# A change to a kernel

A Trainium2 kernel in raw Bass. Each change is traced through the code before it is run; then its result is given, and at the end why.

## The inputs

From the reference program:

~~~python
D_MODEL = 1024
BATCH = 1
SEQ = 1024
DEPTH = 1
HEAD_DIM = 64
N_HEADS_A = 8
N_HEADS_B = 8
N_KV_B = 2
GQA_GROUP = N_HEADS_B // N_KV_B
D_A = N_HEADS_A * HEAD_DIM
D_B = N_HEADS_B * HEAD_DIM
D_KV_B = N_KV_B * HEAD_DIM
D_MIX = D_A + D_B
SPLITS = (D_A, 2 * D_A, 3 * D_A, 4 * D_A, 4 * D_A + D_B, 4 * D_A + D_B + D_KV_B, 4 * D_A + D_B + 2 * D_KV_B)
D_IN = 4 * D_A + 2 * D_B + 2 * D_KV_B
DIL_PATTERNS = ((128, 1), (512, 4), (2048, 16))
BLOCK = 128
GRID_W = 64
ROPE_THETA = 10000.0
N_BUCKETS = 32
MAX_DISTANCE = 1024
PLE_DIM = 256
EPS = 1e-6
NEG_INF = -1e30
kernel_name = "hybrid_dilated_gqa2drope_encoder_layer"
_drawn_inputs = setup_inputs
def setup_inputs(seed: int = 0) -> dict:
    key = jax.random.key(seed)
    ks = jax.random.split(key, 13)
    f32 = jnp.float32
    x = jax.random.normal(ks[0], (BATCH, SEQ, D_MODEL), f32)
    p = jax.random.normal(ks[1], (DEPTH, BATCH, SEQ, PLE_DIM), f32)
    ln_g = 1.0 + 0.02 * jax.random.normal(ks[2], (DEPTH, D_MODEL), f32)
    w_in = jax.random.normal(ks[3], (DEPTH, D_MODEL, D_IN), f32) * D_MODEL ** -0.5
    qn_a = 1.0 + 0.02 * jax.random.normal(ks[4], (DEPTH, HEAD_DIM), f32)
    kn_a = 1.0 + 0.02 * jax.random.normal(ks[5], (DEPTH, HEAD_DIM), f32)
    qn_b = 1.0 + 0.02 * jax.random.normal(ks[6], (DEPTH, HEAD_DIM), f32)
    kn_b = 1.0 + 0.02 * jax.random.normal(ks[7], (DEPTH, HEAD_DIM), f32)
    w_out = jax.random.normal(ks[8], (DEPTH, D_MIX, D_MODEL), f32) * D_MIX ** -0.5
    w_ple = jax.random.normal(ks[9], (DEPTH, PLE_DIM, D_MODEL), f32) * PLE_DIM ** -0.5
    w_pgate = jax.random.normal(ks[10], (DEPTH, D_MODEL, D_MODEL), f32) * D_MODEL ** -0.5
    rel_bias = 0.5 * jax.random.normal(ks[11], (N_BUCKETS, N_HEADS_A), f32)
    return {"x": x, "p": p, "ln_g": ln_g, "w_in": w_in, "qn_a": qn_a, "kn_a": kn_a,
            "qn_b": qn_b, "kn_b": kn_b, "w_out": w_out, "w_ple": w_ple,
            "w_pgate": w_pgate, "rel_bias": rel_bias}
def setup_inputs(seed=0):
    import zlib
    import numpy as np
    out = dict(_drawn_inputs(seed))
    spreads = {}
    factors = {'ln_g': 8.0,
     'qn_a': 8.0,
     'kn_a': 8.0,
     'qn_b': 8.0,
     'kn_b': 8.0,
     'rel_bias': 2.916,
     'p': 3.567,
     'w_ple': 3.582,
     'w_pgate': 5.101}
    for name, (base, spread) in spreads.items():
        noise = np.random.default_rng([zlib.crc32(name.encode()), seed]).standard_normal(out[name].shape)
        drawn = base * np.exp(spread * noise) if base else spread * noise
        out[name] = __import__('jax').numpy.asarray(drawn.astype(out[name].dtype))
    for name, factor in factors.items():
        out[name] = (out[name] * factor).astype(out[name].dtype)
    return out
~~~

## The kernel

This version passes the check below. Parts that the changes do not touch are left out, as marked.

~~~python
import math
from contextlib import ExitStack
import concourse.bass as bass
import numpy as np
from concourse import mybir
F32 = mybir.dt.float32
F32R = mybir.dt.float32r
ACT = mybir.ActivationFunctionType
ALU = mybir.AluOpType
AX = mybir.AxisListType
P = 128
SEQ = 1024
D_MODEL = 1024
HD = 64
MT = SEQ // P
KT = D_MODEL // P
N_BUCKETS, MAX_DISTANCE = 32, 1024
DIL_PATTERNS = ((128, 1), (512, 4), (2048, 16))
GRID_W = 64
EPS = 1e-6
MASKED = 1e30
CHUNKS = [("qb", 2048, 512), ("kvb", 2560, 256), ("qa", 0, 512), ("ka", 512, 512),
          ("va", 1024, 512), ("ga", 1536, 512), ("gb", 2816, 512)]
NC = len(CHUNKS)
STRIPS = 1024
RING = 10
STAGES = 4
SLOT = {"qb": 0, "kvb": 8, "qa": 12, "ka": 20}
N_SLOTS = 28
NB, NA = 8, 8
NH = NB + NA
NGB = 2 * NB
NG = NGB + NA
FIRST_GROUP = [2 * j if j < NB else j + NB for j in range(NH)]
HEAD = [g // 2 if g < NGB else g - NB for g in range(NG)]
KVV = [j // 4 if j < NB else j - 6 for j in range(NH)]
NEWKV = [j == 0 or KVV[j] != KVV[j - 1] for j in range(NH)]
KV_FIRST = {KVV[j]: j for j in reversed(range(NH))}
KV_LAST = {KVV[j]: j for j in range(NH)}
UB = 4 * NGB
UA = 16
RES = 4
SPAN = 256
HALO = 64
VW = 2 * HD + 2
NORMS = NGB + 2 * NA
def t_lag(g):
    return 10 if g < NGB else 14
def back_slot(g, h):
    if g < NGB:
        return 8 * g + 22
    return 8 * g + h + (29 if g < NG - 1 else 25)
LAST_SLOT = back_slot(NG - 1, 1) + 1
def units_before(g):
    return 4 * g if g <= NGB else UB + UA * (g - NGB)
def scores_before(g):
    return 4 * g if g <= NGB else UB + 8 * (g - NGB)
def scores_of_head(j):
    return scores_before(FIRST_GROUP[j] + (2 if j < NB else 1))
def q_slot(j):
    return SLOT["qb"] + j if j < NB else SLOT["qa"] + j - NB
def k_slot(v):
    return SLOT["kvb"] + v if v < 2 else SLOT["ka"] + v - 2
def slot_of(tau, extra=0):
    for g in range(NG):
        i = tau - 8 * g - t_lag(g) - extra
        if 0 <= i < 8:
            return g, i
    return None
def key_range(m):
    return (HALO if m == 0 else 0), (SPAN - HALO if m == MT - 1 else SPAN)
def hybrid_layer(nc, x, p, ln_g, w_in, qn_a, kn_a, qn_b, kn_b, w_out, w_ple, w_pgate, rel_bias,
                 ident_c, perm_c, onehot_c, mask_c, cos_c, sin_c, out):
    ctx = ExitStack()
    with ctx:
        def alloc(stack, name, shape, dt=F32):
            return stack.enter_context(nc.sbuf_tensor(name, shape, dt))
        def sem(name):
            return ctx.enter_context(nc.semaphore(name))
        heads_d = nc.dram_tensor("heads_scratch", (N_SLOTS, P, MT * HD), F32, kind="Internal").ap()
        v_t = nc.dram_tensor("v_scratch", (NA, SEQ, 2 * HD), F32, kind="Internal")
        strip_t = nc.dram_tensor("strip_scratch", (NA, STRIPS), F32, kind="Internal")
        strip_d = strip_t.ap()
        least_t = nc.dram_tensor("least_scratch", (2, 2, SEQ), F32, kind="Internal")
        ident = alloc(ctx, "ident", [P, P])
        ring = alloc(ctx, "w_ring", [P, RING, 2, 512], F32R)
        stage = alloc(ctx, "w_stage", [P, STAGES, 512])
        gates = alloc(ctx, "gates", [P, MT, 1024])
        small = alloc(ctx, "small", [P, 64])
        gT = small[:, 0:8]
        negmax = small[:, 8:12]
        rden = small[:, 16:24].rearrange("p (b i) -> p b i", b=2)
        rstd = small[:, 24:32]
        den = small[:, 40:56].rearrange("p (g u) -> p g u", g=4)
        with ExitStack() as st:
# ... lines 96 to 98 left out
            sq = alloc(st, "sq", [P, 2, 512])
            sig = alloc(st, "sig", [P, 2, 512])
            gains = alloc(st, "gains", [P, 4, HD])
            ss = alloc(st, "ss", [P, 2, 8, MT])
        tables = rope[:, 0:2048].rearrange("p (t m d) -> p t m d", t=8, m=MT)
        rope_tmp = rope[:, 2048:4096].rearrange("p (t h m d) -> p t h m d", t=2, h=4, m=MT)
        va_lo = rope[:, :].rearrange("p (h m d) -> p h m d", h=8, m=MT)
        rawf = raw[:, :, :, :, :].rearrange("p b h m d -> p (b h m d)")
        xst = rawf[:, 0:4096].rearrange("p (b n) -> p b n", b=4)
        onehot = rawf[0:32, 4096:4096 + STRIPS]
        strip_s = rawf[0:8, 6144:6144 + STRIPS]
        relb = small[0:32, 32:40]
        cs = sq[:, :, :].rearrange("p b n -> p (b n)")[:, 0:512].rearrange("p (t m d) -> p t m d", t=2, m=MT)
        with ExitStack() as st:
            probs = alloc(st, "probs", [P, 2, 4, SEQ])
            PT = alloc(st, "PT", [P, 3, 2, 512], F32R)
            OT = alloc(st, "OT", [P, 2, 512])
# ... lines 116 to 118 left out
            QT = alloc(st, "QT", [P, 2, SEQ], F32R)
            KTs = alloc(st, "KTs", [P, 2, 2, SEQ], F32R)
            VB = alloc(st, "VB", [P, 2, MT, 2, HD], F32R)
# ... lines 122 to 134 left out
            xadd = alloc(st, "xadd", [P, 4, 512])
            et = alloc(st, "et", [P, 4, 512])
            ot = alloc(st, "ot", [P, 4, 512])
        ps = ctx.enter_context(nc.psum_tensor("ps", [P, 8, 512], F32))
        consts_in = sem("consts_in")
        mask_in = sem("mask_in")
        x_in = [sem(f"x_in{i}") for i in range(4)]
        tables_in = sem("tables_in")
        w_in_s = [sem(f"w_in_s{i}") for i in range(STAGES)]
        w_hi = sem("w_hi")
        w_split = sem("w_split")
        w_used = sem("w_used")
        x_sum = sem("x_sum")
        x_var = sem("x_var")
        x_std = sem("x_std")
        x_rstd = sem("x_rstd")
        xt_ready = sem("xt_ready")
        xt_hi = sem("xt_hi")
        xt_lo = sem("xt_lo")
        strip_mm = sem("strip_mm")
        strip_add = sem("strip_add")
# ... lines 156 to 159 left out
        evac_act = sem("evac_act")
# ... lines 161 to 166 left out
        spilled = [sem(f"spilled{c}") for c in range(5)]
# ... lines 168 to 171 left out
        v_low = sem("v_low")
# ... lines 173 to 203 left out
        slices = []
        for _, c0, n in CHUNKS:
# ... lines 206 to 211 left out
        S_OUT, S_FIN = NC * KT, (NC + 2) * KT
        NS = len(slices)
        def outputs_before(g, h):
            return g if g < NGB else NGB + 2 * (g - NGB) + h
# ... lines 216 to 218 left out
        for kind in "kq":
# ... lines 220 to 237 left out
        def turn_bank(what, n):
            return ps[:, (4, 5, 7)[turns[what, n] % 3], :]
        def wait_turn(pe, what, n):
            if turns[what, n] >= 3:
                before, k = turn_of[turns[what, n] - 3]
                pe.wait_ge({"probs": pt_lo, "head": misc_done, "back": norm_done}[before], k + 1)
        def spill(sp, c):
            kind, _, n = CHUNKS[c]
            if kind == "va":
                sp.wait_ge(v_low, MT)
                for h in range(NA):
                    for part, src in enumerate((va_lo[:, h], raw[:, c % 2, h])):
                        dst = bass.AP(v_t, h * SEQ * P + part * HD, [[P, P], [P * P, MT], [1, HD]])
                        sp.dma_start(dst, src).then_inc(spilled[c], 16)
                return
            h0, nh = SLOT[kind], n // HD
            sp.wait_ge(normed, c + 1)
            sp.wait_ge(evac_act, MT * (c + 1))
            sp.dma_start(heads_d[h0:h0 + nh].rearrange("h p f -> p h f"),
                         raw[:, c % 2, 0:nh].rearrange("p h m d -> p h (m d)")).then_inc(spilled[c], 16)
        def load_head(sp, j):
            v = KVV[j]
            if j == 0:
                for c in range(2):
                    sp.wait_ge(spilled[c], 16)
                sp.wait_ge(spilled[4], 32 * NA)
            if j == NB:
                for c in range(2, 4):
                    sp.wait_ge(spilled[c], 16)
            if NEWKV[j]:
                if v >= 1:
# ... lines 269 to 280 left out
        def load_bias(sp, h):
            if h == 0:
                sp.wait_ge(strip_out, 16)
            if h >= 2:
                sp.wait_ge(max_done, UB + UA * (h - 1))
            sp.dma_start(U4[:, h % 2, :], bass.AP(strip_t, h * STRIPS + 512, [[1, P], [1, SPAN + P]]))\
                .then_inc(u_in[h % 2], 16)
            sp.dma_start(U1[:, h % 2, :], bass.AP(strip_t, h * STRIPS, [[1, P], [1, SPAN]]))\
                .then_inc(u_in[h % 2], 16)
        def load_va(sp, h):
            if h == 0:
                sp.wait_ge(spilled[4], 32 * NA)
                sp.wait_ge(v_ones, 1)
            if h >= 2:
# ... lines 295 to 306 left out
        def least_dram(n, kind):
            dims = [[8, P], [1, 8]] if kind == 0 else [[2, P], [256, 4], [1, 2]]
            return lambda of: bass.AP(least_t, (2 * (n % 2) + of) * SEQ, dims)
        def least_sbuf(which, n, kind):
            row = least[:, which, n % 2, kind, :]
            return row if kind == 0 else row.rearrange("p (a b) -> p a b", b=2)
        def put_least(sp, n, kind):
            sp.wait_ge(max_done, UB + UA * n + 8 * (kind + 1))
            if n >= 2:
                sp.wait_ge((other1_in, other4_in)[kind], 16 * (n - 1))
            sp.dma_start(least_dram(n, kind)(kind), least_sbuf(0, n, kind), allow_slow_non_contiguous=True)\
                .then_inc((least4_out, least1_out)[kind], 16)
        def get_least(sp, n, kind):
            sp.wait_ge((least1_out, least4_out)[kind], 16 * (n + 1))
            if n >= 2:
                sp.wait_ge(least_done, n - 1)
            sp.dma_start(least_sbuf(1, n, kind), least_dram(n, kind)(1 - kind), allow_slow_non_contiguous=True)\
                .then_inc((other4_in, other1_in)[kind], 16)
        def swap(sp, j):
            v = KVV[j]
            sp.wait_ge(misc_done, n_misc[j, "k", 1] + 1)
            if v >= 2:
                sp.wait_ge(s_ready, scores_of_head(KV_LAST[v - 2]))
            sp.dma_start(KTs[0:HD, v % 2, 1, :].bitcast(F32), KTs[HD:P, v % 2, 0, :].bitcast(F32)).then_inc(k_swap, 16)
            sp.dma_start(KTs[HD:P, v % 2, 1, :].bitcast(F32), KTs[0:HD, v % 2, 0, :].bitcast(F32)).then_inc(k_swap, 16)
        def wait_used(eng, s):
            c, k = divmod(s, KT) if s < S_FIN else (NC + 2 + (s - S_FIN) // 10, (s - S_FIN) % 10)
            if k == (KT if s < S_FIN else 10) - 1:
                eng.wait_ge(acc_ready, MT * (c + 1))
            else:
                eng.wait_ge(w_used, (KT - 1) * min(c, NC + 2) + 9 * max(c - NC - 2, 0) + k + 1)
        def hi_slice(act, s):
            w = slices[s][3]
            act.wait_ge(w_in_s[s % STAGES], 16 * (s // STAGES + 1))
            if s >= RING:
                wait_used(act, s - RING)
            act.activation(ring[:, s % RING, 0, 0:w], stage[:, s % STAGES, 0:w], ACT.Copy)\
                .then_inc(w_hi, 1)
        def gate_bank(n):
            q, i = divmod(n, 2)
            return 4 * (q % 2) + i
        def fill_bank(f):
            if f < 20:
                return 4 + f % 4
            xf = f - 20
            return xf % 4 if xf < 8 else 4 + xf % 4
        def fill_place(f, part):
            bank = ps[:, fill_bank(f), :].rearrange("p (i n) -> p i n", i=4)
            if 16 <= f < 20:
                m0 = 2 * (f - 16)
                dst = pT[:, part, :, m0 * P:(m0 + 2) * P].rearrange("p k (m n) -> p m k n", m=2)
                return ps[:, fill_bank(f), :].rearrange("p (m k n) -> p m k n", m=2, k=2), dst
            y = f if f < 16 else f - 20
            m, g = divmod(y, 2)
            return bank, yT[:, part, 4 * g:4 * g + 4, m * P:(m + 1) * P]
        def x_lo(dv, f):
            m, b = divmod(f, 2)
            dv.wait_ge(xt_hi, f + 1)
            for i in range(4):
                k = 4 * b + i
                ins = dv.scalar_tensor_tensor(out=hT[:, 1, k, m * P:(m + 1) * P],
                                              in0=ps[:, 4 + f % 4, i * P:(i + 1) * P], scalar=gT[:, k:k + 1],
                                              in1=hT[:, 0, k, m * P:(m + 1) * P].bitcast(F32),
                                              op0=ALU.mult, op1=ALU.subtract)
            ins.then_inc(xt_lo, 1)
        block = ctx.enter_context(nc.Block())
        @block.sync
        def _(sp):
            def load_slice(s):
                src, k, c0, n = slices[s]
                if s >= STAGES:
                    sp.wait_ge(w_split, s - STAGES + 1)
                sp.dma_start(stage[:, s % STAGES, 0:n], src[k * P:(k + 1) * P, c0:c0 + n])\
                    .then_inc(w_in_s[s % STAGES], 16)
            def load_x(m):
                if m >= 4:
                    sp.wait_ge(xt_ready, 2 * (m - 3))
                    sp.wait_ge(x_sum, m - 3)
                sp.dma_start(xst[:, m % 4, :], x[0, m * P:(m + 1) * P, :]).then_inc(x_in[m % 4], 16)
            for m in range(4):
                load_x(m)
                load_slice(m)
            for m in range(4, MT):
                load_x(m)
                load_slice(STAGES + m - 4)
            sp.wait_ge(strip_add, STRIPS // 512)
            sp.dma_start(strip_d, strip_s).then_inc(strip_out, 16)
            s = STAGES + MT - 4
            for c in range(NC):
                while s < min(KT * (c + 1) + RING, S_OUT + RING):
                    load_slice(s)
                    s += 1
                if 1 <= c <= 5:
# ... lines 400 to 449 left out
        def _(gp):
            n = [0]
            def link(ins):
                n[0] += 1
                ins.then_inc(pool, 1)
                gp.wait_ge(pool, n[0])
            def split_slice(s):
                w = slices[s][3]
                gp.wait_ge(w_hi, s + 1)
                gp.tensor_tensor(ring[:, s % RING, 1, 0:w], stage[:, s % STAGES, 0:w],
                                 ring[:, s % RING, 0, 0:w].bitcast(F32), ALU.subtract)\
                    .then_inc(w_split, 1)
            def split(dst_hi, dst_lo, src, done):
                link(gp.tensor_copy(dst_hi, src))
                gp.tensor_tensor(dst_lo, src, dst_hi.bitcast(F32), ALU.subtract).then_inc(done, 1)
            for i, g in enumerate((qn_a, kn_a, qn_b, kn_b)):
                gp.dma_start(gains[:, i, :], g[0].partition_broadcast(P)).then_inc(tables_in, 16)
            gp.dma_start(cs[:, 0], cos_c.rearrange("(m p) d -> p m d", p=P)).then_inc(tables_in, 16)
            gp.dma_start(cs[:, 1], sin_c.rearrange("(m p) d -> p m d", p=P)).then_inc(tables_in, 16)
            def split_head(j):
                v = KVV[j]
                if NEWKV[j]:
                    gp.wait_ge(nat_in[1], 16 * (v + 1))
                    if v >= 1:
                        gp.wait_ge(misc_ready, n_misc[KV_FIRST[v - 1], "k", 1] + 1)
                    split(ks[:, :, 0:HD], ks[:, :, HD:P], nat[:, 1], k_split)
                gp.wait_ge(nat_in[0], 16 * (j + 1))
                if j >= 1:
                    gp.wait_ge(misc_ready, n_misc[j - 1, "q", 1] + 1)
                split(qs[:, :, 0:HD], qs[:, :, HD:P], nat[:, 0], q_split)
                if NEWKV[j] and v < 2:
                    gp.wait_ge(nat_in[2], 16 * (v + 1))
                    split(VB[:, v % 2, :, 0, :], VB[:, v % 2, :, 1, :], nat[:, 2], v_split)
            for s in range(S_OUT + RING - KT):
                split_slice(s)
            gp.wait_ge(spilled[3], 16)
            split_head(0)
            for s in range(S_OUT + RING - KT, S_OUT + RING):
                split_slice(s)
            gp.wait_ge(acc_ready, MT * NC)
            gp.wait_ge(gate_done, 2 * MT)
            link(gp.memset(V4[:, :, :, P:VW].bitcast(F32), 1.0))
            link(gp.memset(V1[:, :, :, P:VW].bitcast(F32), 1.0))
            link(gp.memset(V1[0:P - HALO, :, 0, 0:P].bitcast(F32), 0.0))
            gp.memset(V1[HALO:P, :, MT, 0:P].bitcast(F32), 0.0).then_inc(v_ones, 1)
            gp.wait_ge(v_ones, 1)
            for j in range(1, NH):
                split_head(j)
            for s in range(S_OUT + RING, NS):
                split_slice(s)
        @block.scalar
        def _(act):
            act.dma_start(ident[:, :], ident_c).then_inc(consts_in, 16)
            act.dma_start(gT, ln_g[0].rearrange("(k p) -> p k", p=P), allow_slow_non_contiguous=True)\
                .then_inc(consts_in, 16)
            act.dma_start(relb, rel_bias).then_inc(mask_in, 16)
            act.dma_start(onehot, onehot_c).then_inc(mask_in, 16)
            act.dma_start(strip_s, mask_c).then_inc(mask_in, 16)
            def x_squares(m):
                act.wait_ge(x_in[m % 4], 16 * (m // 4 + 1))
                if m >= 1:
                    act.wait_ge(x_sum, m)
                act.activation(sig[:, :, :].rearrange("p b n -> p (b n)"), xst[:, m % 4, :], ACT.Square,
                               accum_out=rstd[:, m:m + 1]).then_inc(x_sum, 1)
            def x_hi(f):
                m, b = divmod(f, 2)
                act.wait_ge(xt_ready, f + 1)
                for i in range(4):
                    k = 4 * b + i
                    ins = act.activation(hT[:, 0, k, m * P:(m + 1) * P], ps[:, 4 + f % 4, i * P:(i + 1) * P],
                                         ACT.Copy, scale=gT[:, k:k + 1])
                ins.then_inc(xt_hi, 1)
            act.wait_ge(consts_in, 32)
            for m in range(4):
                x_squares(m)
                x_hi(2 * m)
                x_hi(2 * m + 1)
                hi_slice(act, m)
            for k in range(KT):
                if k % 2 == 0:
                    x_squares(4 + k // 2)
                x_hi(8 + k)
                if 4 + k < RING:
                    hi_slice(act, 4 + k)
            act.wait_ge(x_var, 1)
            act.activation(rstd, rstd, ACT.Sqrt).then_inc(x_std, 1)
            act.wait_ge(x_rstd, 1)
            def evac(c, m):
                kind, _, n = CHUNKS[c]
                a = MT * c + m
                bank = ps[:, a % 8, :]
                if kind in ("ga", "gb"):
                    act.wait_ge(acc_ready, a + 1)
                    c0 = 0 if kind == "ga" else 512
# ... lines 544 to 548 left out
                if c >= 2 and m == 0:
                    act.wait_ge(spilled[c - 2], 16)
                if c == 1 and m == 0:
                    act.wait_ge(strip_out, 16)
                if kind == "va":
                    act.activation(raw[:, c % 2, :, m, :].bitcast(F32R), bank.rearrange("p (h d) -> p h d", d=HD),
                                   ACT.Copy, scale=rstd[:, m:m + 1]).then_inc(evac_act, 1)
                    return
                if kind != "va":
# ... lines 558 to 562 left out
                act.activation(raw[:, c % 2, 0:nh, m, :], bank[:, 0:n].rearrange("p (h d) -> p h d", d=HD),
                               ACT.Copy, scale=rstd[:, m:m + 1]).then_inc(evac_act, 1)
            def std(c):
                act.wait_ge(var_ready, c + 1)
                st = ss[:, c % 2, 0:2 if CHUNKS[c][0] == "kvb" else 8]
                act.activation(st, st, ACT.Sqrt).then_inc(std_ready, 1)
# ... lines 569 to 584 left out
            def head_copy(j, kind, b, src):
# ... lines 586 to 591 left out
                else:
# ... lines 593 to 595 left out
                    dst = KTs[:, v % 2, 0, 512 * b:512 * b + 512]
                act.activation(dst, src, ACT.Copy).then_inc(misc_done, 1)
            act.wait_ge(spilled[3], 16)
            act.wait_ge(spilled[4], 32 * NA)
            for b in range(4):
                head_copy(0, "kq"[b // 2], b % 2, ps[:, b, :])
# ... lines 602 to 605 left out
            for tau in range(LAST_SLOT + 1):
                for G in range(NG):
                    if G < NGB and tau == 8 * G + 20:
                        act.wait_ge(pv_done, 8 * G + 8)
                        if G >= 2:
                            act.wait_ge(back_ready, G - 1)
                        act.activation(OT[:, G % 2, :], ps[:, 6, :], ACT.Copy).then_inc(ot_done, 1)
                    for h in range(2):
                        if G >= NGB and tau == 8 * G + 22 + 2 * h:
                            act.wait_ge(pv_done, 8 * G + 6 + 2 * h)
                            act.wait_ge(back_ready, outputs_before(G, h) - 1)
                            act.activation(OT[0:HD + 1, h, :].rearrange("p (a i r) -> p a r i", i=32, r=RES),
                                           ps[0:HD + 1, 3 + 3 * h, :].rearrange("p (a r i) -> p a r i", r=RES, i=32),
                                           ACT.Copy).then_inc(ot_done, 1)
                if slot_of(tau - 1):
                    G, kt = slot_of(tau - 1)
                    t = 8 * G + kt
                    act.wait_ge(pt_ready, t + 1)
                    if t >= 3:
                        act.wait_ge(pv_done, t - 2)
                    act.activation(PT[:, t % 3, 0, :], turn_bank("probs", t), ACT.Copy).then_inc(pt_hi, 1)
                if tau >= 3 and (tau - 3) % 2 == 0 and (tau - 3) // 2 < UB:
                    u = (tau - 3) // 2
                    G = u // 4
# ... lines 630 to 635 left out
                    act.activation(probs[:, G % 2, u % 4, :], src, ACT.Exp, bias=negmax[:, u % 4:u % 4 + 1],
                                   scale=-1.0, accum_out=den[:, G % 4, u % 4:u % 4 + 1]).then_inc(p_ready, 1)
                n, i = divmod(tau - 8 * NGB - 12, 8)
                if 0 <= n < NA:
# ... lines 640 to 654 left out
            def fill_hi(f):
                act.wait_ge(f_ready, f + 1)
                if f == 0:
                    act.wait_ge(pv_done, 8 * NG)
                    act.wait_ge(norm_done, NORMS)
                bank, dst = fill_place(f, 0)
                act.activation(dst, bank, ACT.Copy).then_inc(f_hi, 1)
            for f in range(16):
                fill_hi(f)
# ... lines 664 to 672 left out
            for n in range(16):
                if n == 6:
                    for s in range(S_FIN + 10, NS):
                        hi_slice(act, s)
                act.wait_ge(acc_ready, MT * NC + 16 + n + 1)
                if n >= 4:
                    act.wait_ge(out_calc, n - 3)
                act.activation(et[:, n % 4, :], ps[:, gate_bank(n), :], ACT.Sigmoid).then_inc(g_sig, 1)
        @block.vector
        def _(dv):
            n = [0]
            def link(ins):
                n[0] += 1
                ins.then_inc(dve, 1)
                dv.wait_ge(dve, n[0])
            dv.wait_ge(tables_in, 96)
            for i in (0, 2):
                link(dv.tensor_scalar(gains[:, i], gains[:, i], -float(HD) ** -0.5, None, ALU.mult))
            for i, g in enumerate((2, 3)):
                ge = gains[:, g, 0::2].unsqueeze(1).broadcast_to([P, MT, HD // 2])
                go = gains[:, g, 1::2].unsqueeze(1).broadcast_to([P, MT, HD // 2])
                for t, (tab, gg) in enumerate(((0, ge), (1, go), (1, ge), (0, go))):
                    ins = dv.tensor_tensor(tables[:, 4 * i + t], cs[:, tab], gg, ALU.mult)
            link(ins)
            dv.wait_ge(mask_in, 48)
            for b in range(STRIPS // 512):
                dv.wait_ge(strip_mm, b + 1)
                dv.tensor_tensor(strip_s[:, 512 * b:512 * b + 512], ps[0:8, b, :],
                                 strip_s[:, 512 * b:512 * b + 512], ALU.add).then_inc(strip_add, 1)
            dv.wait_ge(consts_in, 32)
            for f in range(2 * MT):
                x_lo(dv, f)
            dv.wait_ge(x_sum, MT)
            dv.tensor_scalar(rstd, rstd, 1.0 / D_MODEL, EPS, ALU.mult, ALU.add).then_inc(x_var, 1)
            dv.wait_ge(x_std, 1)
            dv.reciprocal(rstd, rstd).then_inc(x_rstd, 1)
            dv.wait_ge(x_rstd, 1)
            for c in range(NC):
                kind, _, w = CHUNKS[c]
                if kind in ("ga", "gb"):
                    continue
                if kind == "va":
                    dv.wait_ge(spilled[1], 16)
                    for m in range(MT):
                        dv.wait_ge(evac_act, MT * c + m + 1)
                        dv.scalar_tensor_tensor(out=va_lo[:, :, m, :].bitcast(F32R),
                                                in0=ps[:, (MT * c + m) % 8, :].rearrange("p (h d) -> p h d", d=HD),
                                                scalar=rstd[:, m:m + 1], in1=raw[:, c % 2, :, m, :],
                                                op0=ALU.mult, op1=ALU.subtract).then_inc(v_low, 1)
                    continue
                nh = 2 if kind == "kvb" else 8
                for m in range(MT):
                    e = MT * c + m
                    dv.wait_ge(sq_ready, e + 1)
                    dv.tensor_reduce(ss[:, c % 2, 0:nh, m],
                                     sq[:, e % 2, 0:nh * HD].rearrange("p (h d) -> p h d", d=HD), AX.X, ALU.add)\
                        .then_inc(sq_used, 1)
                st = ss[:, c % 2]
                dv.wait_ge(sq_used, MT * (c + 1))
                dv.tensor_scalar(st[:, 0:nh], st[:, 0:nh], 1.0 / HD, EPS, ALU.mult, ALU.add).then_inc(var_ready, 1)
                dv.wait_ge(std_ready, c + 1)
                link(dv.reciprocal(st[:, 0:nh], st[:, 0:nh]))
                dv.wait_ge(evac_act, MT * (c + 1))
                r = raw[:, c % 2, 0:nh].rearrange("p h m d -> p (h m) d")
                rs = st[:, 0:nh].rearrange("p h m -> p (h m)").unsqueeze(2).broadcast_to([P, nh * MT, HD])
                link(dv.tensor_tensor(r, r, rs, ALU.mult))
                if kind in ("qa", "ka"):
                    g = gains[:, 0 if kind == "qa" else 1].unsqueeze(1).broadcast_to([P, nh * MT, HD])
                    dv.tensor_tensor(r, r, g, ALU.mult).then_inc(normed, 1)
                    continue
                t0 = 0 if kind == "qb" else 4
                for h0 in range(0, nh, 4):
                    hh = min(4, nh)
                    x1 = raw[:, c % 2, h0:h0 + hh, :, 0::2]
                    x2 = raw[:, c % 2, h0:h0 + hh, :, 1::2]
                    tmp = rope_tmp[:, :, 0:hh]
                    def tab(t):
                        return tables[:, t0 + t].unsqueeze(1).broadcast_to([P, hh, MT, HD // 2])
                    dv.tensor_tensor(tmp[:, 0], x2, tab(1), ALU.mult)
                    dv.tensor_tensor(tmp[:, 1], x1, tab(2), ALU.mult)
                    dv.tensor_tensor(x1, x1, tab(0), ALU.mult)
                    link(dv.tensor_tensor(x2, x2, tab(3), ALU.mult))
                    dv.tensor_tensor(x1, x1, tmp[:, 0], ALU.subtract)
                    ins = dv.tensor_tensor(x2, x2, tmp[:, 1], ALU.add)
                    if h0 + hh < nh:
                        link(ins)
                ins.then_inc(normed, 1)
            for tau in range(LAST_SLOT + 1):
                if tau >= 2 and tau % 2 == 0 and (tau - 2) // 2 < UB:
                    u = (tau - 2) // 2
                    dv.wait_ge(s_ready, u + 1)
                    if u >= 4:
                        dv.wait_ge(p_ready, u - 3)
                    src = ps[:, 2 * (u % 2):2 * (u % 2) + 2, :].rearrange("p b n -> p (b n)")
                    dv.tensor_reduce(negmax[:, u % 4:u % 4 + 1], src, AX.X, ALU.min).then_inc(max_done, 1)
                a, i = divmod(tau - 8 * NGB - 1, 8)
                if 0 <= a < NA:
                    G = NGB + a
# ... lines 771 to 806 left out
                if slot_of(tau - 1):
# ... lines 808 to 810 left out
                    dv.tensor_tensor(PT[:, t % 3, 1, :], turn_bank("probs", t), PT[:, t % 3, 0, :].bitcast(F32),
                                     ALU.subtract).then_inc(pt_lo, 1)
                if tau - 1 in misc_at and misc_at[tau - 1][0] == "back":
                    _, G, _, h = misc_at[tau - 1]
# ... lines 815 to 829 left out
                    y = gates[:, m0:m0 + 4, c0:c0 + HD]
                    dv.tensor_tensor(y, ynorm[:, :, 0:HD], y, ALU.mult).then_inc(norm_done, 1)
            def fill_lo(f):
                dv.wait_ge(f_hi, f + 1)
                bank, dst = fill_place(f, 1)
                _, hi = fill_place(f, 0)
                dv.tensor_tensor(dst, bank, hi.bitcast(F32), ALU.subtract).then_inc(f_lo, 1)
            def add_x(k):
                c, m = divmod(k, MT)
                dv.wait_ge(acc_ready, MT * NC + k + 1)
                dv.wait_ge(xadd_in[k % 4], 16 * (k // 4 + 1))
                dv.tensor_tensor(gates[:, m, 512 * c:512 * c + 512], ps[:, k % 8, :], xadd[:, k % 4, :], ALU.add)\
                    .then_inc(xn_add, 1)
# ... lines 843 to 856 left out
            for k in range(16):
# ... lines 858 to 860 left out
                if k >= 4:
                    dv.wait_ge(out_dma[k % 4], 16 * (k // 4))
                link(dv.tensor_tensor(e, ps[:, gate_bank(k) + 2, :], e, ALU.mult))
                dv.tensor_tensor(ot[:, k % 4, :], e, gates[:, m, 512 * f:512 * f + 512], ALU.add)\
                    .then_inc(out_calc, 1)
        @block.tensor
        def _(pe):
            pe.wait_ge(mask_in, 48)
            for b in range(STRIPS // 512):
                pe.matmul(ps[0:8, b, :], relb, onehot[:, 512 * b:512 * b + 512], start=True, stop=True)\
                    .then_inc(strip_mm, 1)
            def x_transposes(f):
                m, b = divmod(f, 2)
                pe.wait_ge(x_in[m % 4], 16 * (m // 4 + 1))
                if f >= 4:
                    pe.wait_ge(xt_lo, f - 3)
                for i in range(4):
                    ins = pe.transpose(ps[:, 4 + f % 4, i * P:(i + 1) * P],
                                       xst[:, m % 4, (4 * b + i) * P:(4 * b + i + 1) * P], ident[:, :])
                ins.then_inc(xt_ready, 1)
            pe.wait_ge(consts_in, 32)
            for f in range(MT):
                x_transposes(f)
            def product(dst, lhs, rhs, first, last):
                pe.matmul(dst, lhs[0], rhs[0], start=first, stop=False)
                pe.matmul(dst, lhs[1], rhs[0], start=False, stop=False)
                return pe.matmul(dst, lhs[0], rhs[1], start=False, stop=last)
            def head_transposes(j, kind, b, dst):
                pe.wait_ge(q_split if kind == "q" else k_split, (j if kind == "q" else KVV[j]) + 1)
                src = qs if kind == "q" else ks
                for i in range(4):
                    ins = pe.transpose(dst[:, i * P:(i + 1) * P], src[:, 4 * b + i, :].bitcast(F32), ident[:, :])
                ins.then_inc(misc_ready, 1)
            pe.wait_ge(strip_add, STRIPS // 512)
            pe.wait_ge(xt_lo, MT)
            for c, (kind, _, w) in enumerate(CHUNKS):
                for half in range(2):
                    for k in range(KT):
                        s = KT * c + k
                        if half == 0:
                            pe.wait_ge(w_split, s + 1)
                        if c == 0 and half == 0:
                            x_transposes(MT + k)
                        if c == 0 and half == 1 and k == 0:
                            pe.wait_ge(xt_lo, 2 * MT)
                        if c == NC - 1 and half == 1 and k >= 4:
                            b = k - 4
                            pe.wait_ge(gate_done, MT + b + 1)
                            head_transposes(0, "kq"[b // 2], b % 2, ps[:, b, :])
                        for i in range(4):
                            m = 4 * half + i
                            a = MT * c + m
                            if k == 0 and c >= 1:
                                if CHUNKS[c - 1][0] in ("ga", "gb"):
                                    pe.wait_ge(gate_done, MT * (c - 6) + m + 1)
                                elif CHUNKS[c - 1][0] == "va":
                                    pe.wait_ge(v_low, m + 1)
                                else:
                                    pe.wait_ge(evac_act, MT * (c - 1) + m + 1)
                            lhs = [hT[:, part, k, m * P:(m + 1) * P] for part in range(2)]
                            rhs = [ring[:, s % RING, part, 0:w] for part in range(2)]
# ... lines 922 to 926 left out
            for tau in range(LAST_SLOT):
# ... lines 928 to 1030 left out
                if tau in misc_at:
# ... lines 1032 to 1036 left out
                    else:
                        G = j
# ... lines 1039 to 1076 left out
            for c in range(2):
                for half in range(2):
                    for k in range(KT):
                        s = S_OUT + KT * c + k
                        if half == 0:
                            pe.wait_ge(w_split, s + 1)
                        if c == 0 and half == 0:
                            fill(8 + k)
# ... lines 1085 to 1105 left out
            for f in range(2):
                for q in range(4):
# ... lines 1108 to 1110 left out
                    for k in range(KT + 2):
                        s = S_FIN + (KT + 2) * f + k
                        if q == 0:
                            pe.wait_ge(w_split, s + 1)
                            if f == 0 and k < 8:
                                fill(28 + k)
# ... lines 1117 to 1132 left out
def t5_bucket(rel):
    nb = N_BUCKETS // 2
    max_exact = nb // 2
    ret = np.where(rel > 0, nb, 0)
    n = np.abs(rel)
    nf = np.maximum(n, max_exact).astype(np.float32)
    large = max_exact + (np.log(nf / np.float32(max_exact)) / np.float32(math.log(MAX_DISTANCE / max_exact))
                         * np.float32(nb - max_exact)).astype(np.int32)
    return ret + np.where(n < max_exact, n, np.minimum(large, nb - 1))
def shape_constants():
    ident = np.eye(P, dtype=np.float32)
# ... lines 1144 to 1161 left out
_INS = ["x", "p", "ln_g", "w_in", "qn_a", "kn_a", "qn_b", "kn_b", "w_out", "w_ple", "w_pgate", "rel_bias"]
_OUTS = [((1, SEQ, D_MODEL), "float32")]
def kernel(**inputs):
# ... lines 1165 to 1172 left out
    for name, a in every.items():
        arrays[f"in_{name}_dram"] = a
        args.append(nc.dram_tensor(f"in_{name}_dram", a.shape, _mybir.dt.from_np(a.dtype), kind="ExternalInput").ap())
    for i, (shape, dtype) in enumerate(_OUTS):
        dt = _mybir.dt.from_np(_np.dtype(dtype))
        args.append(nc.dram_tensor(f"out_{i}_dram", shape, dt, kind="ExternalOutput").ap())
# ... lines 1179 to 1183 left out
~~~

## The check

Each version is built for the chip and then run in the instruction-level simulator with its race detector on. The run must end, and the outputs must be finite and agree with the reference within bounds. A version can fail by a data race, a semaphore race, a deadlock, NaN or inf, wrong values, a read of memory that it has not written, or a refusal by the build. The simulator fills memory that was never written with NaN and refuses most reads of bytes that still belong to an earlier tile. The race detector takes semaphore waits and drains, with what follows from them, as order. Queue order serves between TensorE's matmuls and transposes, except in the row-tile case below; on another engine it does not order a compute instruction's write after an earlier compute instruction's read, whatever the distance. It also counts as data races, when nothing orders them, two engines on one PSUM bank and 32-partition quadrant, reads included; two matmuls from different row tiles of one tiling mode into one bank and quadrant; and two Pool instructions in which different Q7 cores both read or both write the same 16 partitions, the cores being counted from each operand's start partition. A wait on an engine's compute instruction covers its earlier compute instructions. Most reads of SBUF or PSUM bytes last written under another tensor's name are refused, padding included.

## Change 1, to the kernel above

~~~diff
--- before.py
+++ after.py
@@ -104,7 +104,7 @@
         rope_tmp = rope[:, 2048:4096].rearrange("p (t h m d) -> p t h m d", t=2, h=4, m=MT)
         va_lo = rope[:, :].rearrange("p (h m d) -> p h m d", h=8, m=MT)
         rawf = raw[:, :, :, :, :].rearrange("p b h m d -> p (b h m d)")
-        xst = rawf[:, 0:4096].rearrange("p (b n) -> p b n", b=4)
+        xst = gates
         onehot = rawf[0:32, 4096:4096 + STRIPS]
         strip_s = rawf[0:8, 6144:6144 + STRIPS]
         relb = small[0:32, 32:40]
@@ -138,7 +138,7 @@
         ps = ctx.enter_context(nc.psum_tensor("ps", [P, 8, 512], F32))
         consts_in = sem("consts_in")
         mask_in = sem("mask_in")
-        x_in = [sem(f"x_in{i}") for i in range(4)]
+        x_in = [sem(f"x_in{i}") for i in range(MT)]
         tables_in = sem("tables_in")
         w_in_s = [sem(f"w_in_s{i}") for i in range(STAGES)]
         w_hi = sem("w_hi")
@@ -340,7 +340,8 @@
             act.wait_ge(w_in_s[s % STAGES], 16 * (s // STAGES + 1))
             if s >= RING:
                 wait_used(act, s - RING)
-            act.activation(ring[:, s % RING, 0, 0:w], stage[:, s % STAGES, 0:w], ACT.Copy)\
+            gain = gT[:, s % KT:s % KT + 1] if s < S_OUT else 1.0
+            act.activation(ring[:, s % RING, 0, 0:w], stage[:, s % STAGES, 0:w], ACT.Copy, scale=gain)\
                 .then_inc(w_hi, 1)
         def gate_bank(n):
             q, i = divmod(n, 2)
@@ -359,16 +360,10 @@
             y = f if f < 16 else f - 20
             m, g = divmod(y, 2)
             return bank, yT[:, part, 4 * g:4 * g + 4, m * P:(m + 1) * P]
-        def x_lo(dv, f):
+        def x_place(f, part):
             m, b = divmod(f, 2)
-            dv.wait_ge(xt_hi, f + 1)
-            for i in range(4):
-                k = 4 * b + i
-                ins = dv.scalar_tensor_tensor(out=hT[:, 1, k, m * P:(m + 1) * P],
-                                              in0=ps[:, 4 + f % 4, i * P:(i + 1) * P], scalar=gT[:, k:k + 1],
-                                              in1=hT[:, 0, k, m * P:(m + 1) * P].bitcast(F32),
-                                              op0=ALU.mult, op1=ALU.subtract)
-            ins.then_inc(xt_lo, 1)
+            return (ps[:, 4 + f % 4, :].rearrange("p (i n) -> p i n", i=4),
+                    hT[:, part, 4 * b:4 * b + 4, m * P:(m + 1) * P])
         block = ctx.enter_context(nc.Block())
         @block.sync
         def _(sp):
@@ -379,15 +374,15 @@
                 sp.dma_start(stage[:, s % STAGES, 0:n], src[k * P:(k + 1) * P, c0:c0 + n])\
                     .then_inc(w_in_s[s % STAGES], 16)
             def load_x(m):
-                if m >= 4:
-                    sp.wait_ge(xt_ready, 2 * (m - 3))
-                    sp.wait_ge(x_sum, m - 3)
-                sp.dma_start(xst[:, m % 4, :], x[0, m * P:(m + 1) * P, :]).then_inc(x_in[m % 4], 16)
-            for m in range(4):
+                sp.dma_start(xst[:, m, :], x[0, m * P:(m + 1) * P, :]).then_inc(x_in[m], 16)
+            load_x(0)
+            for m in range(1, 4):
                 load_x(m)
-                load_slice(m)
+                load_slice(m - 1)
+            load_slice(3)
             for m in range(4, MT):
                 load_x(m)
+            for m in range(4, MT):
                 load_slice(STAGES + m - 4)
             sp.wait_ge(strip_add, STRIPS // 512)
             sp.dma_start(strip_d, strip_s).then_inc(strip_out, 16)
@@ -456,9 +451,14 @@
             def split_slice(s):
                 w = slices[s][3]
                 gp.wait_ge(w_hi, s + 1)
-                gp.tensor_tensor(ring[:, s % RING, 1, 0:w], stage[:, s % STAGES, 0:w],
-                                 ring[:, s % RING, 0, 0:w].bitcast(F32), ALU.subtract)\
-                    .then_inc(w_split, 1)
+                hi = ring[:, s % RING, 0, 0:w].bitcast(F32)
+                if s < S_OUT:
+                    gp.scalar_tensor_tensor(out=ring[:, s % RING, 1, 0:w], in0=stage[:, s % STAGES, 0:w],
+                                            scalar=gT[:, s % KT:s % KT + 1], in1=hi,
+                                            op0=ALU.mult, op1=ALU.subtract).then_inc(w_split, 1)
+                else:
+                    gp.tensor_tensor(ring[:, s % RING, 1, 0:w], stage[:, s % STAGES, 0:w], hi, ALU.subtract)\
+                        .then_inc(w_split, 1)
             def split(dst_hi, dst_lo, src, done):
                 link(gp.tensor_copy(dst_hi, src))
                 gp.tensor_tensor(dst_lo, src, dst_hi.bitcast(F32), ALU.subtract).then_inc(done, 1)
@@ -480,6 +480,7 @@
                 if NEWKV[j] and v < 2:
                     gp.wait_ge(nat_in[2], 16 * (v + 1))
                     split(VB[:, v % 2, :, 0, :], VB[:, v % 2, :, 1, :], nat[:, 2], v_split)
+            gp.wait_ge(consts_in, 32)
             for s in range(S_OUT + RING - KT):
                 split_slice(s)
             gp.wait_ge(spilled[3], 16)
@@ -506,31 +507,25 @@
             act.dma_start(onehot, onehot_c).then_inc(mask_in, 16)
             act.dma_start(strip_s, mask_c).then_inc(mask_in, 16)
             def x_squares(m):
-                act.wait_ge(x_in[m % 4], 16 * (m // 4 + 1))
+                act.wait_ge(x_in[m], 16)
                 if m >= 1:
                     act.wait_ge(x_sum, m)
-                act.activation(sig[:, :, :].rearrange("p b n -> p (b n)"), xst[:, m % 4, :], ACT.Square,
+                act.activation(sig[:, :, :].rearrange("p b n -> p (b n)"), xst[:, m, :], ACT.Square,
                                accum_out=rstd[:, m:m + 1]).then_inc(x_sum, 1)
             def x_hi(f):
-                m, b = divmod(f, 2)
                 act.wait_ge(xt_ready, f + 1)
-                for i in range(4):
-                    k = 4 * b + i
-                    ins = act.activation(hT[:, 0, k, m * P:(m + 1) * P], ps[:, 4 + f % 4, i * P:(i + 1) * P],
-                                         ACT.Copy, scale=gT[:, k:k + 1])
-                ins.then_inc(xt_hi, 1)
+                bank, dst = x_place(f, 0)
+                act.activation(dst, bank, ACT.Copy).then_inc(xt_hi, 1)
             act.wait_ge(consts_in, 32)
-            for m in range(4):
-                x_squares(m)
-                x_hi(2 * m)
-                x_hi(2 * m + 1)
-                hi_slice(act, m)
+            for f in range(MT):
+                x_hi(f)
+                if f % 2 == 1:
+                    hi_slice(act, f // 2)
             for k in range(KT):
-                if k % 2 == 0:
-                    x_squares(4 + k // 2)
                 x_hi(8 + k)
                 if 4 + k < RING:
                     hi_slice(act, 4 + k)
+                x_squares(k)
             act.wait_ge(x_var, 1)
             act.activation(rstd, rstd, ACT.Sqrt).then_inc(x_std, 1)
             act.wait_ge(x_rstd, 1)
@@ -685,6 +680,21 @@
                 n[0] += 1
                 ins.then_inc(dve, 1)
                 dv.wait_ge(dve, n[0])
+            def x_lo(f):
+                dv.wait_ge(xt_hi, f + 1)
+                bank, dst = x_place(f, 1)
+                dv.tensor_tensor(dst, bank, x_place(f, 0)[1].bitcast(F32), ALU.subtract).then_inc(xt_lo, 1)
+            for f in range(4):
+                x_lo(f)
+            dv.wait_ge(mask_in, 48)
+            for b in range(STRIPS // 512):
+                dv.wait_ge(strip_mm, b + 1)
+                dv.tensor_tensor(strip_s[:, 512 * b:512 * b + 512], ps[0:8, b, :],
+                                 strip_s[:, 512 * b:512 * b + 512], ALU.add).then_inc(strip_add, 1)
+            for f in range(4, MT):
+                x_lo(f)
+            for f in range(MT, 2 * MT):
+                x_lo(f)
             dv.wait_ge(tables_in, 96)
             for i in (0, 2):
                 link(dv.tensor_scalar(gains[:, i], gains[:, i], -float(HD) ** -0.5, None, ALU.mult))
@@ -694,14 +704,6 @@
                 for t, (tab, gg) in enumerate(((0, ge), (1, go), (1, ge), (0, go))):
                     ins = dv.tensor_tensor(tables[:, 4 * i + t], cs[:, tab], gg, ALU.mult)
             link(ins)
-            dv.wait_ge(mask_in, 48)
-            for b in range(STRIPS // 512):
-                dv.wait_ge(strip_mm, b + 1)
-                dv.tensor_tensor(strip_s[:, 512 * b:512 * b + 512], ps[0:8, b, :],
-                                 strip_s[:, 512 * b:512 * b + 512], ALU.add).then_inc(strip_add, 1)
-            dv.wait_ge(consts_in, 32)
-            for f in range(2 * MT):
-                x_lo(dv, f)
             dv.wait_ge(x_sum, MT)
             dv.tensor_scalar(rstd, rstd, 1.0 / D_MODEL, EPS, ALU.mult, ALU.add).then_inc(x_var, 1)
             dv.wait_ge(x_std, 1)
@@ -865,21 +867,23 @@
                     .then_inc(out_calc, 1)
         @block.tensor
         def _(pe):
+            def x_transposes(f):
+                m, b = divmod(f, 2)
+                pe.wait_ge(x_in[m], 16)
+                if f >= 4:
+                    pe.wait_ge(xt_lo, f - 3)
+                for i in range(4):
+                    ins = pe.transpose(ps[:, 4 + f % 4, i * P:(i + 1) * P],
+                                       xst[:, m, (4 * b + i) * P:(4 * b + i + 1) * P], ident[:, :])
+                ins.then_inc(xt_ready, 1)
+            pe.wait_ge(consts_in, 32)
+            for f in range(4):
+                x_transposes(f)
             pe.wait_ge(mask_in, 48)
             for b in range(STRIPS // 512):
                 pe.matmul(ps[0:8, b, :], relb, onehot[:, 512 * b:512 * b + 512], start=True, stop=True)\
                     .then_inc(strip_mm, 1)
-            def x_transposes(f):
-                m, b = divmod(f, 2)
-                pe.wait_ge(x_in[m % 4], 16 * (m // 4 + 1))
-                if f >= 4:
-                    pe.wait_ge(xt_lo, f - 3)
-                for i in range(4):
-                    ins = pe.transpose(ps[:, 4 + f % 4, i * P:(i + 1) * P],
-                                       xst[:, m % 4, (4 * b + i) * P:(4 * b + i + 1) * P], ident[:, :])
-                ins.then_inc(xt_ready, 1)
-            pe.wait_ge(consts_in, 32)
-            for f in range(MT):
+            for f in range(4, MT):
                 x_transposes(f)
             def product(dst, lhs, rhs, first, last):
                 pe.matmul(dst, lhs[0], rhs[0], start=first, stop=False)
~~~

### Trace

1. Hunks in order.
   - `xst = gates`: the x staging moves from `raw` to `gates` [P, 8, 1024].
   - `x_in` grows from 4 to 8 semaphores.
   - `hi_slice` scales by `gT[:, s % KT]` for `s < S_OUT`.
   - `x_lo` is replaced by `x_place` (banks 4..7, hT).
   - SP: `load_x` loses its waits, and the loads are reordered.
   - Pool: `split_slice` uses `scalar_tensor_tensor`, and a `consts_in` wait is added.
   - ACT: `x_hi` becomes one instruction, and the squares move.
   - DVE: x_lo and the strips now come before the tables.
   - PE: four transposes now precede the strip matmuls (banks 0, 1).

2. Mathematics of the gain. hT used to hold x times g, and now holds x. `load_slice` takes rows `k*P:(k+1)*P`, so partition p of slice s holds row k*128+p. `gT` is loaded by `"(k p) -> p k"`, so column k on partition p is g[k*128+p]. PE reads `s = KT * c + k`, so s % 8 = k: slice 0 uses column 0, slice 27 column 3, slice 55 column 7. `S_OUT` = 56, so slice 56 onward (`S_OUT + KT * c + k`) gets 1.0 and the plain subtract. hi is the rounded w·g and lo is w·g − hi, so the three-term product still forms x·(w g). `x_squares` always read unscaled x. The lines that build `slices` are partly left out, but PE's own indexing gives the same k. Values hold.

3. Is the new Pool instruction legal? `stage`, `ring` and `gT` are all in SBUF, and the scalar is [P, 1] fp32. No PSUM operand appears, which is what the Trainium skill's GPSIMD page forbids. The same builder with the same multiply and subtract runs on DVE in the old x_lo, with an F32R output. The Trainium skill does not say whether Pool takes this opcode. No printed line refuses it, so some risk stays. All operands start at partition 0, so each Q7 core stays on its own 16 partitions. The gT bytes: Pool waits `consts_in` 32, the total of both DMAs, before slice 0. ACT waits 32 before its first hi_slice.

4. `gates` as the x home. x is 8 tiles of 1024 floats, exactly MT × 1024. Eight DMAs write disjoint rows, each on its own semaphore, waited at 16 by both PE and ACT. No slot is reused, so the removed `xt_ready` and `x_sum` waits guarded nothing that remains. Who writes `gates` next? ACT's evac for "ga", c = 5, after `acc_ready` 41 or later. PE's last transpose, f = 15, precedes those matmuls on PE. The last square, m = 7, increments x_sum to 8. DVE waits `x_sum, MT` and raises x_var, and ACT waits `x_var, 1`. That orders ACT's own later write after its read too. The name stays `gates` throughout.

5. `raw` after the move. `onehot` is floats 4096..5119 and `strip_s` is 6144..7167, both in half 1. Chunk 0 writes half 0, which now has no earlier user. Chunk 1 waits `strip_out`, which follows strip_add and therefore both strip matmuls.

6. PE start. f = 0..3 go to banks 4..7 with x_in[0] and x_in[1], and no xt_lo. Then mask_in 48 and the matmuls into banks 0, 1. Then f = 4 waits xt_lo 1, f = 5 waits 2, f = 7 waits 4. Could xt_lo 1 depend on the strips? DVE runs `for f in range(4): x_lo(f)` before them, and ACT's x_hi(0..3) needs only xt_ready 1..4. So DVE reaches the strips with xt_lo = 4, and the strips need strip_mm 1, 2, which PE issues before f = 4. No cycle. Reuse of bank 4 at f = 4 waits xt_lo 1, which is after DVE's read, itself after xt_hi 1. The PSUM page's bank rule is met: ACT reads the bank, then DVE, then PE writes.

7. ACT and SP first trips. ACT does hi_slice(0) after x_hi(1), and hi_slice(3) after x_hi(7). SP issues slices 0..3 without waits, and all eight x loads come before slice 4, which waits w_split 1. Pool splits slice 0 once w_hi is 1. Slices 5, 6, 7 wait w_split 2, 3, 4, from hi_slice 1..3. No circle through x.

8. PE chunk 0, half 0. Before it: strip_add 2 and xt_lo 8. k = 0: w_split 1, transposes f = 8 waits xt_lo 5. ACT then does x_hi(8), hi_slice(4), x_squares(0). k = 4: w_split 5 needs hi_slice(4), issued in ACT's k = 0 trip after x_hi(8), whose transposes came in PE's k = 0 trip. k = 7: w_split 8 needs hi_slice(7), in ACT's k = 3 trip, after x_hi(11). Each need precedes its user. f = 15 waits xt_lo 12. Half 1 waits xt_lo 16 before writing banks 4..7. Half 0's banks 0..3 were freed by strip_add. hT for m = 0..3 is f = 0..7, covered by xt_lo 8.

9. Squares. For m = 1..7 `act.wait_ge(x_sum, m)` orders the rewrite of `sig`. m = 0 has none before it. The columns rstd[:, 0..7] are written by ACT, then read by DVE after x_sum 8. gT is columns 0..7 of `small` and rstd columns 24..31, so Pool's reads are of different bytes.

10. Did moving the tables break the life of `cs`, which sits in `sq`? ACT's evac squares write `sq` from chunk 0 on (those lines are left out). The tables are still built before x_var, and `link(ins)` waits for them to complete. ACT waits x_var and x_rstd before any evac, so the reads of `cs` come first. The tables' own wait `tables_in, 96` counts six DMAs of 16.

11. DVE lost `consts_in`. Its new x_lo reads only PSUM and hT, no gT, so nothing needs it. PE and ACT keep theirs. `mask_in` 48 is three DMAs.

12. Shapes. Bank viewed as "p (i n)" gives [128, 4, 128], and `hT[:, part, 4*b:4*b+4, m*P:...]` gives [128, 4, 128]. f = 15: m = 7, b = 1, k 4..7, columns 896..1023, bank 7. The same form, with `hi.bitcast(F32)`, serves in fill_lo. Four extra semaphores are small against the 256 on the core, of which some are reserved, though the full list is partly left out.

13. Weighing. No race, cycle or value fault was found. The riskiest access is x in `gates` against evac's later write. `dv.wait_ge(x_sum, MT)` with `act.wait_ge(x_var, 1)` and evac's `acc_ready` closes it. The remaining doubt is Pool's `scalar_tensor_tensor` at the build. The forecast is a pass.

Verdict before the run: it passes the check (chance of passing: 82 in 100).

### Result

The version was refused by the build.

~~~text
ValueError: I-605: Engine Pool is invalid for TensorScalarPtr instruction. Must be DVE. A scalar_tensor_tensor runs only on the Vector engine (DVE), and the compiler refuses the program. Use nc.vector.scalar_tensor_tensor
  line 1183, in kernel: hybrid_layer(nc, *args)
  line 444, in hybrid_layer: @block.gpsimd
  line 485, in _: split_slice(s)
  line 456, in split_slice: gp.scalar_tensor_tensor(out=ring[:, s % RING, 1, 0:w], in0=stage[:, s % STAGES, 0:w],
~~~

## Trying a fix

Steps 3 and 13 left this doubt open: I-605 refuses `gp.scalar_tensor_tensor` in `split_slice` (line 456). Pool needs w·g from an accepted opcode: `tensor_tensor` multiply by broadcast `gT`, then a linked subtract. Moving the split to DVE would disturb its order. `va` already uses DVE.

~~~diff
--- before.py
+++ after.py
@@ -453,11 +453,9 @@
                 gp.wait_ge(w_hi, s + 1)
                 hi = ring[:, s % RING, 0, 0:w].bitcast(F32)
+                src = stage[:, s % STAGES, 0:w]
                 if s < S_OUT:
-                    gp.scalar_tensor_tensor(out=ring[:, s % RING, 1, 0:w], in0=stage[:, s % STAGES, 0:w],
-                                            scalar=gT[:, s % KT:s % KT + 1], in1=hi,
-                                            op0=ALU.mult, op1=ALU.subtract).then_inc(w_split, 1)
-                else:
-                    gp.tensor_tensor(ring[:, s % RING, 1, 0:w], stage[:, s % STAGES, 0:w], hi, ALU.subtract)\
-                        .then_inc(w_split, 1)
+                    gain = gT[:, s % KT].unsqueeze(1).broadcast_to([P, w])
+                    link(gp.tensor_tensor(src, src, gain, ALU.mult))
+                gp.tensor_tensor(ring[:, s % RING, 1, 0:w], src, hi, ALU.subtract).then_inc(w_split, 1)
             def split(dst_hi, dst_lo, src, done):
                 link(gp.tensor_copy(dst_hi, src))
~~~

`w_hi` puts ACT's read of the stage before the in-place multiply, `link` puts the multiply before the subtract, and `w_split` still guards the reload. Every operand starts at partition 0. The link adds 56 counts to `pool`, which likely only Pool waits on. The remaining risks are the broadcast view of one column and a fault that the build error hid; a pass is likely. Chance of passing: 84 in 100.

The patched version passed the check.

The run confirms that the build accepts the multiply and the subtract on Pool, and that values and order hold under the check; the patched version was not run on a chip. The patch cures the fault. The gain stays in the weights, at the price of one more Pool instruction and a wait in each of 56 slices. That only Pool likely waits on `pool` rests on left-out lines. No run shown here tries these splits on DVE, so that they would disturb its order there is not shown.

## Why change 1 failed

The rule comes from the message: a `scalar_tensor_tensor` runs only on the Vector engine. Memory space, shape and order take no part in it. What kept these lines legal before the change was the plain `tensor_tensor` subtract on Pool. It was enough because the gain was applied to x, by ACT in `x_hi` and by DVE in `x_lo`.

On a chip. The build refuses this version, so no program exists and nothing reaches a chip.

The trace in hindsight. Step 3 named the right line but weighed it wrongly. It asked whether the Pool instruction is legal and answered with memory and partitions. It then leaned on "The same builder with the same multiply and subtract runs on DVE", which says nothing about Pool, and went on because "No printed line refuses it". The absence of a refusal is not a permission.

The printed code held a hint, though no proof: before the change each printed `scalar_tensor_tensor` (in `x_lo` and for "va") is issued by `dv`, while the printed Pool compute calls are `tensor_tensor`, `tensor_copy` and `memset`. The call was new to this engine and was the riskiest line, yet step 13 called x in `gates` the riskiest access and left the Pool call as a remaining doubt. The patched version keeps to an opcode that Pool already ran.

Step 1 counts four transposes before the strip matmuls. Each `x_transposes(f)` issues four, so `for f in range(4)` issues sixteen.

Step 8 says that banks 0..3 were freed by strip_add. The strips use only banks 0 and 1, and banks 2 and 3 had no earlier user.

To carry over. When a change gives Pool an opcode that the passing code issues only on the Vector engine, check the opcode's engine before its operands: `scalar_tensor_tensor` is refused on Pool, whatever memory and partitions it uses.
